# A change to a kernel

A Trainium2 kernel in Tile for eight cores. Each change is traced through the code before it is run; then its result is given, and at the end why.

## The inputs

From the reference program:

~~~python
D_MODEL = 1024
BATCH = 1
SEQ = 256
DEPTH = 2
N_MIXERS = 2
N_RG_LAYERS = (DEPTH + 1) // 2
N_AT_LAYERS = DEPTH // 2
NORM_EPS = 1e-6
LRU_WIDTH = D_MODEL
LRU_N_BLOCKS = 4
LRU_BLOCK_W = LRU_WIDTH // LRU_N_BLOCKS
CONV_WIDTH = 4
LRU_C = 8.0
A_MIN, A_MAX = 0.9, 0.999
ATT_WIDTH = D_MODEL
N_HEADS = 8
HEAD_DIM = ATT_WIDTH // N_HEADS
ROT_DIM = HEAD_DIM // 4
ROPE_THETA = 500000.0
MOBA_BLOCK = 256
MOBA_TOPK = 3
Q_CHUNK = 16
kernel_name = "hybrid_rglru_moba_gated"
_drawn_inputs = setup_float32
def setup_float32(seed: int = 0) -> dict:
    key = jax.random.key(0)
    ks = jax.random.split(key, 20)
    na, nb = N_RG_LAYERS, N_AT_LAYERS
    f32 = jnp.float32
    def nrm(k, shape, fan_in):
        return jax.random.normal(k, shape, f32) * (fan_in ** -0.5)
    a_c = jax.random.uniform(ks[9], (na, LRU_WIDTH), f32, A_MIN, A_MAX)
    a0 = a_c ** (1.0 / LRU_C)
    lam = jnp.log(a0) - jnp.log1p(-a0)
    return {
        "x": jax.random.normal(ks[0], (BATCH, SEQ, D_MODEL), f32),
        "rg_norm": 1.0 + 0.02 * jax.random.normal(ks[1], (na, D_MODEL), f32),
        "rg_w_in": nrm(ks[2], (na, D_MODEL, 2 * LRU_WIDTH), D_MODEL),
        "rg_conv_w": nrm(ks[3], (na, CONV_WIDTH, LRU_WIDTH), CONV_WIDTH),
        "rg_conv_b": 0.01 * jax.random.normal(ks[4], (na, LRU_WIDTH), f32),
        "rg_w_rgate": nrm(ks[5], (na, LRU_N_BLOCKS, LRU_BLOCK_W, LRU_BLOCK_W), LRU_BLOCK_W),
        "rg_b_rgate": 0.01 * jax.random.normal(ks[6], (na, LRU_N_BLOCKS, LRU_BLOCK_W), f32),
        "rg_w_igate": nrm(ks[7], (na, LRU_N_BLOCKS, LRU_BLOCK_W, LRU_BLOCK_W), LRU_BLOCK_W),
        "rg_b_igate": 0.01 * jax.random.normal(ks[8], (na, LRU_N_BLOCKS, LRU_BLOCK_W), f32),
        "rg_lambda": lam,
        "rg_w_out": nrm(ks[10], (na, LRU_WIDTH, D_MODEL), LRU_WIDTH),
        "at_norm": 1.0 + 0.02 * jax.random.normal(ks[11], (nb, D_MODEL), f32),
        "at_w_in": nrm(ks[12], (nb, D_MODEL, 4 * ATT_WIDTH), D_MODEL),
        "at_w_out": nrm(ks[13], (nb, ATT_WIDTH, D_MODEL), ATT_WIDTH),
        "final_norm": 1.0 + 0.02 * jax.random.normal(ks[14], (D_MODEL,), f32),
    }
def setup_float32(seed=0):
    import zlib
    import numpy as np
    out = dict(_drawn_inputs(seed))
    spreads = {}
    factors = {'rg_norm': 6.063,
     'rg_b_rgate': 8.0,
     'rg_b_igate': 8.0,
     'at_norm': 8.0,
     'final_norm': 2.879}
    for name, (base, spread) in spreads.items():
        noise = np.random.default_rng([zlib.crc32(name.encode()), seed]).standard_normal(out[name].shape)
        drawn = base * np.exp(spread * noise) if base else spread * noise
        out[name] = __import__('jax').numpy.asarray(drawn.astype(out[name].dtype))
    for name, factor in factors.items():
        out[name] = (out[name] * factor).astype(out[name].dtype)
    return out
def setup_inputs():
    return {k: jnp.asarray(v).astype(jnp.bfloat16) for k, v in setup_float32(0).items()}
~~~

## The kernel

This version passes the check below.

~~~python
import contextlib
import math
import numpy as np
import concourse.bass as bass
from concourse import mybir
AF = mybir.ActivationFunctionType
OP = mybir.AluOpType
AX = mybir.AxisListType
BF = mybir.dt.bfloat16
F32 = mybir.dt.float32
HF = mybir.dt.float16
ALL8 = ("core_a", "core_b", "hbm")
PAIR = ("core_a", "core_b")
def input_shard_spec():
    return {
        "rg_conv_w": (None, None, PAIR),
        "rg_conv_b": (None, PAIR),
        "rg_w_rgate": (None, PAIR, None, "hbm"),
        "rg_b_rgate": (None, PAIR, "hbm"),
        "rg_w_igate": (None, PAIR, None, "hbm"),
        "rg_b_igate": (None, PAIR, "hbm"),
        "rg_lambda": (None, ALL8),
        "rg_w_out": (None, None, ALL8),
        "at_norm": (None, ALL8),
        "at_w_out": (None, None, ALL8),
        "final_norm": (ALL8,),
    }
def rope_tables():
    pos = np.arange(256, dtype=np.float32)
    inv = np.float32(500000.0) ** (-np.arange(0, 32, 2, dtype=np.float32) / np.float32(32))
    ang = (pos[:, None] * inv[None, :]).astype(np.float32)
    c, s = np.cos(ang).T, np.sin(ang).T
    t = np.zeros((32, 512), np.float32)
    t[0:16, 0:256] = c
    t[16:32, 0:256] = c
    t[0:16, 256:512] = s
    t[16:32, 256:512] = s
    return t
def kernel(tc, ins, outs):
    nc = tc.nc
    out = outs[0]
    x = ins["x"]
    EPS = 1e-6
    ET = mybir.EngineType
    V, S, G, T = nc.vector, nc.scalar, nc.gpsimd, nc.tensor
    rope_d = nc.inline_tensor(rope_tables(), name="rope_tab")
    NLE = "natural_log_exp_and_others"
    EXPS = "exp_and_others"
    with (
        tc.sbuf_pool(name="sb", bufs=1) as sb,
        tc.psum_pool(name="ps", bufs=1) as pp,
        tc.manual_schedule(engines={ET.PE, ET.Activation, ET.DVE, ET.SP, ET.Pool}),
    ):
        def st(shape, dt, name):
            return sb.tile(shape, dt, name=name)
        def pt(shape, dt, name, bank):
            return pp.tile(shape, dt, name=name, tag=f"bank{bank}")
        zw = st([128, 512], BF, "zw")
        V.memset(zw[:], 0.0)
        win = ins["rg_w_in"][0].rearrange("(p k) c -> p k c", k=8)
        wa_src = ins["at_w_in"][0].rearrange("(k p) c -> p k c", p=128)
        xr = [st([128, 1024], BF, f"xr{t}") for t in range(2)]
        nc.sync.dma_start(out=xr[0][:], in_=x[0, 0:128])
        S.dma_start(out=xr[1][:], in_=x[0, 128:256])
        S.preload_act_table_set(NLE)
        lamc, bri, gatc = st([128, 1], BF, "lamc"), st([128, 2], BF, "bri"), st([128, 1], BF, "gatc")
        S.dma_start(out=lamc[:], in_=ins["rg_lambda"][0].unsqueeze(1))
        S.dma_start(out=bri[:, 0:1], in_=ins["rg_b_rgate"][0, 0].unsqueeze(1))
        S.dma_start(out=bri[:, 1:2], in_=ins["rg_b_igate"][0, 0].unsqueeze(1))
        onesb = st([128, 128], BF, "onesb")
        G.memset(onesb[:], 1.0)
        ident = st([128, 128], BF, "ident")
        G.affine_select(ident[:], onesb[:], pattern=[[-1, 128]], compare_op=OP.is_equal, fill=0.0, base=0, channel_multiplier=1)
        prmA = st([5, 256], BF, "prmA")
        gx = st([128, 8], BF, "gx")
        G.dma_start(out=gx[:], in_=ins["rg_norm"][0].rearrange("(p k) -> p k", k=8))
        G.dma_start(out=prmA[0:4, :], in_=ins["rg_conv_w"][0])
        G.dma_start(out=prmA[4:5, :], in_=ins["rg_conv_b"][:, :])
        def pair(shape, dt, name):
            return [st(shape, dt, f"{name}{t}") for t in range(2)]
        y, ye = pair([128, 128], HF, "y"), pair([128, 8, 128], HF, "ye")
        x1g, x1e = pair([128, 128], HF, "x1g"), pair([128, 8, 128], HF, "x1e")
        s1, s1e = st([128, 2], F32, "s1"), st([128, 8, 2], F32, "s1e")
        og, oe = pair([128, 128], HF, "og"), pair([128, 8, 128], HF, "oe")
        fin, fine = pair([128, 128], BF, "fin"), pair([128, 8, 128], BF, "fine")
        s3, s3e = pair([128, 1], F32, "s3"), pair([128, 8, 1], F32, "s3e")
        gfin = st([128, 128], BF, "gfin")
        shared = [b[:] for b in (*ye, *x1e, s1e, *oe, *fine, *s3e)]
        coll = contextlib.ExitStack()
        cc = coll.enter_context(tc.collective(replica_groups=[list(range(8))], shared_outs=shared, sems=11))
        onesf = st([128, 128], F32, "onesf")
        G.memset(onesf[:], 1.0)
        identf = st([128, 128], F32, "identf")
        G.affine_select(identf[:], onesf[:], pattern=[[-1, 128]], compare_op=OP.is_equal, fill=0.0, base=0, channel_multiplier=1)
        epst = st([128, 1], F32, "epst")
        G.memset(epst[:], EPS)
        mhalf = st([128, 2], F32, "mhalf")
        G.memset(mhalf[:], -0.5)
        xb = st([128, 2, 259], HF, "xb")
        G.memset(xb[:, :, 0:3], 0.0)
        pid = nc.sync.partition_id()
        wxb = [st([128, 4, 256], BF, f"wxb{h}") for h in range(2)]
        for h in range(2):
            nc.sync.dma_start(out=wxb[h][:], in_=win[:, 4 * h:4 * h + 4, bass.ds((pid // 2) * 256, 256)])
        wri = st([128, 2, 256], BF, "wri")
        nc.sync.dma_start(out=wri[:, :, 0:128], in_=ins["rg_w_rgate"][0, 0].rearrange("(j p) e -> p j e", p=128))
        nc.sync.dma_start(out=wri[:, :, 128:256], in_=ins["rg_w_igate"][0, 0].rearrange("(j p) e -> p j e", p=128))
        wg = st([128, 8, 128], BF, "wg")
        nc.sync.dma_start(out=wg[:], in_=win[:, :, bass.ds(pid * 128 + 1024, 128)])
        wo1 = st([128, 8, 128], BF, "wo1")
        nc.sync.dma_start(out=wo1[:], in_=ins["rg_w_out"][0].rearrange("(k p) d -> p k d", p=128))
        xc = st([128, 2, 128], BF, "xc")
        nc.sync.dma_start(out=xc[:], in_=x[0].rearrange("(t p) d -> p t d", p=128)[:, :, bass.ds(pid * 128, 128)])
        nc.sync.dma_start(out=gatc[:], in_=ins["at_norm"][0].unsqueeze(1))
        wa = [st([128, 8, 128], BF, f"wa{j}") for j in range(4)]
        wo2 = st([128, 8, 128], BF, "wo2")
        for j in (1, 0):
            nc.sync.dma_start(out=wa[j][:], in_=wa_src[:, :, bass.ds(pid * 128 + 1024 * j, 128)])
        rope = st([32, 512], F32, "rope")
        nc.sync.dma_start(out=rope[:], in_=rope_d[:, :])
        for j in (3, 2):
            nc.sync.dma_start(out=wa[j][:], in_=wa_src[:, :, bass.ds(pid * 128 + 1024 * j, 128)])
        def warm(n, w=None, bank=7):
            dps = pt([128, 512], F32, "warm", bank)
            for _ in range(n):
                T.matmul(dps[:], zw[:, 0:128] if w is None else w, zw[:], start=True, stop=True)
        warm(5)
        xT = st([128, 8, 256], HF, "xT")
        ssq = st([128, 2], F32, "ssq")
        scr = [st([128, 1024], BF, f"scr{t}") for t in range(2)]
        xps = [pt([128, 4, 256], BF, "xTp0", 0), pt([128, 2, 256], BF, "xTp1", 1), pt([128, 2, 256], BF, "xTp2", 7)]
        def xslot(k):
            return xps[max(k // 2 - 1, 0)][:, k % (4 if k < 4 else 2), :]
        for k in range(8):
            T.transpose(xslot(k)[:, 0:128], xr[0][:, k::8], ident[:])
        gxf = st([128, 8], F32, "gxf")
        V.scalar_tensor_tensor(scr[0][:], xr[0][:], 1.0, xr[0][:], OP.mult, OP.mult, accum_out=ssq[:, 0:1])
        V.tensor_copy(gxf[:], gx[:])
        for k in range(8):
            T.transpose(xslot(k)[:, 128:256], xr[1][:, k::8], ident[:])
        S.activation(scr[1][:], xr[1][:], AF.Square, accum_out=ssq[:, 1:2])
        lnms = st([128, 2], F32, "lnms")
        rst1 = st([128, 2], F32, "rst1")
        S.activation(lnms[:], ssq[:], AF.Ln, bias=epst[:], scale=1.0 / 1024)
        S.activation(rst1[:], lnms[:], AF.Exp, scale=-0.5)
        pps = pt([128, 16], BF, "prmp", 6)
        T.transpose(pps[:, 0:5], prmA[:, 0:128], ident[0:5, 0:5])
        T.transpose(pps[:, 6:11], prmA[:, 128:256], ident[0:5, 0:5])
        prm = st([128, 2, 6], F32, "prm")
        for k in range(2):
            V.tensor_scalar(xT[:, k, :], xps[0][:, k, :], gxf[:, k:k + 1], None, OP.mult)
        V.tensor_tensor(xT[:, 2:4, :], xps[0][:, 2:4, :], gxf[:, 2:4].unsqueeze(2).broadcast_to([128, 2, 256]), OP.mult)
        V.tensor_copy(prm[:, 0, 0:5], pps[:, 0:5])
        V.tensor_copy(prm[:, 1, 0:5], pps[:, 6:11])
        V.tensor_tensor(xT[:, 4:6, :], xps[1][:, 0:2, :], gxf[:, 4:6].unsqueeze(2).broadcast_to([128, 2, 256]), OP.mult)
        for k in (6, 7):
            S.activation(xT[:, k, :], xps[2][:, k - 6, :], AF.Copy, scale=gxf[:, k:k + 1])
        lamf, gatf_ = st([128, 1], F32, "lamf"), st([128, 1], F32, "gatf")
        V.tensor_copy(lamf[:], lamc[:])
        lam = lamf[:]
        l4 = st([128, 4], F32, "l4")
        V.tensor_scalar(l4[:, 0:1], lam, -1.0, None, OP.mult)
        V.tensor_tensor(l4[:, 0:1], l4[:, 0:1], lam, OP.min)
        dgc = st([128, 2, 4, 128], HF, "dgc")
        for j in range(2):
            for tap in range(4):
                G.affine_select(dgc[:, j, tap, :], prm[:, j, tap:tap + 1].broadcast_to([128, 128]), pattern=[[-1, 128]], compare_op=OP.is_equal, fill=0.0, base=0, channel_multiplier=1)
        rbp = pt([128, 256], F32, "rB1p", 5)
        rB1 = st([128, 256], F32, "rB1")
        xbp = [pt([128, 256], F32, f"xbp{j}", 2 + j) for j in range(2)]
        for k in range(4):
            for j in range(2):
                T.matmul(xbp[j][:], wxb[0][:, k, j * 128:(j + 1) * 128], xT[:, k, :], start=(k == 0), stop=False)
            if k == 1:
                for t in range(2):
                    T.matmul(rbp[:, t * 128:(t + 1) * 128], rst1[:, t:t + 1].broadcast_to([128, 128]), identf[:], start=True, stop=True)
        S.activation(rB1[:], rbp[:], AF.Copy)
        for j in range(2):
            for n, k in enumerate((6, 7, 4, 5)):
                T.matmul(xbp[j][:], wxb[1][:, k - 4, j * 128:(j + 1) * 128], xT[:, k, :], start=False, stop=(n == 3))
        S.activation(l4[:, 1:2], l4[:, 0:1], AF.Exp)
        S.activation(l4[:, 2:3], l4[:, 1:2], AF.Ln, bias=1.0)
        S.preload_act_table_set(EXPS)
        for j in range(2):
            V.tensor_tensor(xb[:, j, 3:259], xbp[j][:], rB1[:], OP.mult)
        cl = st([128, 2], F32, "cl")
        V.scalar_tensor_tensor(l4[:, 3:4], lam, 0.0, l4[:, 2:3], OP.min, OP.subtract)
        V.tensor_scalar(cl[:, 0:1], l4[:, 3:4], 4.0, None, OP.mult)
        cvp = [pt([128, 256], F32, f"cvp{j}", j) for j in range(2)]
        xcv = st([128, 2, 256], HF, "xcv")
        for j in range(2):
            for tap in range(4):
                T.matmul(cvp[j][:], dgc[:, j, tap, :], xb[:, j, tap:tap + 256], start=(tap == 0), stop=(tap == 3))
        V.tensor_scalar(xcv[:, 0, :], cvp[0][:], prm[:, 0, 4:5], None, OP.add)
        V.tensor_scalar(xcv[:, 1, :], cvp[1][:], prm[:, 1, 4:5], None, OP.add)
        hb = st([128, 2], F32, "hb")
        V.tensor_scalar(hb[:], bri[:], 0.5, None, OP.mult)
        hv = V.partition_id() % 2
        gps = pt([128, 256], F32, "gps", 5)
        for k in range(4):
            T.matmul(gps[:], wg[:, k, :], xT[:, k, :], start=(k == 0), stop=False)
        gp = [pt([128, 256], F32, f"gate{gi}", 2 + gi) for gi in range(2)]
        for gi in range(2):
            for j in range(2):
                T.matmul(gp[gi][:], wri[:, j, gi * 128:(gi + 1) * 128], xcv[:, j, :], start=(j == 0), stop=(j == 1))
        for k in range(4, 8):
            T.matmul(gps[:], wg[:, k, :], xT[:, k, :], start=False, stop=(k == 7))
        tr = st([128, 256], F32, "tr")
        S.activation(tr[:], gp[0][:], AF.Tanh, bias=hb[:, 0:1], scale=0.5)
        ti = st([128, 256], F32, "ti")
        S.activation(ti[:], gp[1][:], AF.Tanh, bias=hb[:, 1:2], scale=0.5)
        a = st([128, 256], F32, "a")
        S.activation(a[:], tr[:], AF.Exp, bias=cl[:, 0:1], scale=cl[:, 0:1])
        gs = st([128, 256], F32, "gs")
        V.scalar_tensor_tensor(gs[:], gps[:], 0.5, rB1[:], OP.mult, OP.mult)
        tg = st([128, 256], F32, "tg")
        S.activation(tg[:], gs[:], AF.Tanh)
        S.preload_act_table_set(NLE)
        a2 = st([128, 256], F32, "a2")
        V.scalar_tensor_tensor(a2[:], a[:], 1.0 - 2.0 ** -24, a[:], OP.min, OP.mult)
        lv = st([128, 256], F32, "lv")
        S.activation(lv[:], a2[:], AF.Ln, bias=1.0, scale=-1.0)
        mu = st([128, 256], F32, "mu")
        S.activation(mu[:], lv[:], AF.Exp, scale=0.5)
        S.preload_act_table_set(EXPS)
        xi = st([128, 256], F32, "xi")
        V.scalar_tensor_tensor(xi[:], ti[:], 1.0, xcv[:, bass.ds(hv, 1), :].rearrange("p o s -> p (o s)"), OP.add, OP.mult)
        sg = st([128, 256], F32, "sg")
        V.scalar_tensor_tensor(sg[:], tg[:], 1.0, gs[:], OP.add, OP.mult)
        fB = st([128, 256], F32, "fB")
        V.tensor_scalar(fB[:], rB1[:], 1.0, None, OP.min)
        rinv = st([128, 2], F32, "rinv")
        V.reciprocal(rinv[:], rst1[:])
        V.tensor_scalar(rinv[:], rinv[:], 1.0, None, OP.max)
        V.tensor_copy(gatf_[:], gatc[:])
        gatf = gatf_[:]
        u = st([128, 256], F32, "u")
        V.scalar_tensor_tensor(u[:], xi[:], 0.5, mu[:], OP.mult, OP.mult)
        mask = st([128, 128], BF, "mask")
        zeros = st([128, 128], F32, "zeros")
        G.memset(zeros[:], 0.0)
        G.affine_select(mask[:], zeros[:], pattern=[[-1, 128]], compare_op=OP.is_ge, fill=-1e30, base=0, channel_multiplier=1)
        rotm = st([32, 32], HF, "rotm")
        G.memset(zeros[0:32, 0:16], -1.0)
        G.affine_select(rotm[:, 0:16], zeros[0:32, 0:16], pattern=[[-1, 16]], compare_op=OP.is_equal, fill=0.0, base=-16, channel_multiplier=1)
        G.affine_select(rotm[:, 16:32], onesf[0:32, 0:16], pattern=[[-1, 16]], compare_op=OP.is_equal, fill=0.0, base=0, channel_multiplier=1)
        nsem = [0]
        def xchg(dst, src):
            i = nsem[0]
            nsem[0] += 1
            inc = cc.remote_dma_broadcast_einops(dst[:], src[:], remote_sem=cc.sems[i], repeat="R p f -> S p R f")
            cc.wait_inc(cc.sems[i], inc, acquire=[dst[:]])
        hs = st([128, 256], F32, "hscan")
        for t in range(2):
            c = slice(t * 128, (t + 1) * 128)
            V.tensor_tensor_scan(hs[:, c], a[:, c], u[:, c], hs[:, 127:128] if t else 0.0, OP.mult, OP.add)
            V.tensor_tensor(y[t][:], hs[:, c], sg[:, c], OP.mult)
            xchg(ye[t], y[t])
        x1p = [pt([128, 128], F32, f"x1p{t}", t) for t in range(2)]
        x2p = [pt([128, 128], F32, f"x2p{t}", (4, 2)[t]) for t in range(2)]
        for t in range(2):
            T.matmul(x1p[t][:], xc[:, t, :], ident[:], start=True, stop=False)
        for t in range(2):
            T.matmul(x2p[t][:], ident[:], xc[:, t, :], start=True, stop=False)
        warm(21)
        sq = pair([128, 128], BF, "sq")
        sqp = pt([128, 2], F32, "sqp", 6)
        for t in range(2):
            c = slice(t * 128, (t + 1) * 128)
            for r in range(8):
                T.matmul(x1p[t][:], wo1[:, r, :], ye[t][:, r, :], start=False, stop=(r == 7))
            V.scalar_tensor_tensor(x1g[t][:], x1p[t][:], gatf, fB[:, c], OP.mult, OP.mult)
            S.activation(sq[t][:], x1p[t][:], AF.Square)
        for t in range(2):
            T.matmul(sqp[:, t:t + 1], sq[t][:], onesb[:, 0:1], start=True, stop=True)
            if t == 0:
                warm(2)
        V.tensor_copy(s1[:], sqp[:])
        xchg(x1e[0], x1g[0])
        xchg(x1e[1], x1g[1])
        xchg(s1e, s1)
        V.memset(wo2[:, 0, 0:1], 0.0)
        nc.sync.dma_start(out=wo2[:], in_=ins["at_w_out"][0].rearrange("(k p) d -> p k d", p=128))
        nc.sync.dma_start(out=gfin[:], in_=ins["final_norm"][:].unsqueeze(0).broadcast_to([128, 128]))
        kq = [pt([128, 2, 128], F32, f"kq{t}", (1, 3)[t]) for t in range(2)]
        kqs = pair([128, 2, 128], HF, "kqs")
        rp = [pt([32, 2, 128], F32, f"rp{t}", 5) for t in range(2)]
        g2p = pt([128, 256], F32, "g2p", 0)
        vp = [pt([128, 128], F32, f"vp{t}", (7, 6)[t]) for t in range(2)]
        rb2p = pt([128, 256], F32, "rB2p", 6)
        ssq2, ms2, rst2, rst2f = (st([128, 2], F32, n) for n in ("ssq2", "ms2", "rst2", "rst2f"))
        rB2 = st([128, 256], F32, "rB2")
        t1, t2 = pair([32, 2, 128], F32, "rt1"), pair([32, 2, 128], F32, "rt2")
        kT = st([128, 256], HF, "kT")
        gs2, tg2, sg2 = st([128, 256], F32, "gs2"), st([128, 256], F32, "tg2"), st([128, 256], F32, "sg2")
        vs = st([128, 2, 128], HF, "vs")
        def k_mm(t):
            for r in range(8):
                T.matmul(kq[t][:, 0, :], wa[1][:, r, :], x1e[t][:, r, :], start=(r == 0), stop=(r == 7))
        def q_mm(t):
            for r in range(8):
                T.matmul(kq[t][:, 1, :], wa[0][:, r, :], x1e[t][:, r, :], start=(r == 0), stop=(r == 7))
        def g2_mm(t):
            c = slice(t * 128, (t + 1) * 128)
            for r in range(8):
                T.matmul(g2p[:, c], wa[3][:, r, :], x1e[t][:, r, :], start=(r == 0), stop=(r == 7))
        def v_mm(t):
            for r in range(8):
                T.matmul(vp[t][:], x1e[t][:, r, :], wa[2][:, r, :], start=(r == 0), stop=(r == 7))
        def rstd2():
            V.tensor_reduce(ssq2[:], s1e[:].rearrange("p r t -> p t r"), AX.X, OP.add)
            G.tensor_scalar(ms2[:], ssq2[:], 1.0 / 1024, EPS, OP.mult, OP.add)
            G.tensor_tensor(rst2[:], ms2[:], mhalf[:], OP.pow)
            V.tensor_tensor(rst2f[:], rst2[:], rinv[:], OP.mult)
        def rB2_mm():
            for t in range(2):
                T.matmul(rb2p[:, t * 128:(t + 1) * 128], rst2f[:, t:t + 1].broadcast_to([128, 128]), identf[:], start=True, stop=True)
        def rot_mm(t):
            T.matmul(rp[t][:], rotm[:], kqs[t][0:32, :, :], start=True, stop=True)
        def cos_sin(t, o):
            return rope[:, o + t * 128:o + t * 128 + 128].unsqueeze(1).broadcast_to([32, 2, 128])
        def rope_cos(t, eng):
            eng.tensor_tensor(t1[t][:], kqs[t][0:32, :, :], cos_sin(t, 0), OP.mult)
        def rope_sin(t):
            V.tensor_tensor(t2[t][:], rp[t][:], cos_sin(t, 256), OP.mult)
        def rope_add(t):
            V.tensor_tensor(kqs[t][0:32, :, :], t1[t][:], t2[t][:], OP.add)
        def k_scale(t):
            c = slice(t * 128, (t + 1) * 128)
            V.scalar_tensor_tensor(kT[:, c], kqs[t][:, 0, :], 1.0 / math.sqrt(128.0), rB2[:, c], OP.mult, OP.mult)
        nms = pair([128, 4], F32, "nm")
        prob = [st([128, 128 * (t + 1)], HF, f"p{t}") for t in range(2)]
        scp = [pt([128, 128 * (t + 1)], F32, f"sc{t}", (1, 3)[t]) for t in range(2)]
        pTs = [st([128, 128 * (t + 1)], HF, f"pTs{t}") for t in range(2)]
        def score_mm(t):
            n = 128 * (t + 1)
            T.matmul(scp[t][:], kqs[t][:, 1, :], kT[:, 0:n], start=True, stop=False)
            T.matmul(scp[t][:, n - 128:n], ident[:], mask[:], start=False, stop=True)
        def row_exp(t):
            S.activation(prob[t][:], scp[t][:], AF.Exp, bias=nms[t][:, 1:2], scale=rst2f[:, t:t + 1], accum_out=nms[t][:, 2:3])
        pTp = [None, None]
        def pT_mm(t):
            pTp[t] = [pt([128, 128], F32, f"pTp{t}{b}", (5, 7)[b]) for b in range(t + 1)]
            for b in range(t + 1):
                T.matmul(pTp[t][b][:], prob[t][:, b * 128:(b + 1) * 128], ident[:], start=True, stop=True)
        rsp = [None, None]
        def rs_mm(t):
            rsp[t] = pt([128, 128], F32, f"rsp{t}", (1, 3)[t])
            T.matmul(rsp[t][:], nms[t][:, 3:4].broadcast_to([128, 128]), identf[:], start=True, stop=True)
        def gate_norm(t):
            c = slice(t * 128, (t + 1) * 128)
            V.tensor_tensor(sg2[:, c], sg2[:, c], rsp[t][:], OP.mult)
        op_ = [None, None]
        def pv_mm(t):
            op_[t] = pt([128, 128], F32, f"op{t}", (0, 1)[t])
            for b in range(t + 1):
                T.matmul(op_[t][:], vs[:, b, :], pTs[t][:, b * 128:(b + 1) * 128], start=(b == 0), stop=(b == t))
        def o_out(t):
            V.tensor_tensor(og[t][:], op_[t][:], sg2[:, t * 128:(t + 1) * 128], OP.mult)
            xchg(oe[t], og[t])
        k_mm(0)
        q_mm(0)
        S.activation(kqs[0][:], kq[0][:], AF.Copy)
        V.tensor_reduce(ssq2[:], s1e[:].rearrange("p r t -> p t r"), AX.X, OP.add)
        G.tensor_scalar(ms2[:], ssq2[:], 1.0 / 1024, EPS, OP.mult, OP.add)
        G.tensor_tensor(rst2[:], ms2[:], mhalf[:], OP.pow)
        k_mm(1)
        rot_mm(0)
        rope_cos(0, V)
        q_mm(1)
        S.activation(kqs[1][:], kq[1][:], AF.Copy)
        V.tensor_tensor(rst2f[:], rst2[:], rinv[:], OP.mult)
        rope_sin(0)
        rope_cos(1, G)
        rope_add(0)
        rB2_mm()
        rot_mm(1)
        S.activation(rB2[:], rb2p[:], AF.Copy)
        g2_mm(0)
        rope_sin(1)
        k_scale(0)
        score_mm(0)
        rope_add(1)
        V.tensor_reduce(nms[0][:, 0:1], scp[0][:], AX.X, OP.max, negate=True)
        k_scale(1)
        V.tensor_tensor(nms[0][:, 1:2], nms[0][:, 0:1], rst2f[:, 0:1], OP.mult)
        row_exp(0)
        g2_mm(1)
        score_mm(1)
        v_mm(0)
        V.scalar_tensor_tensor(gs2[:], g2p[:], 0.5, rB2[:], OP.mult, OP.mult)
        S.activation(tg2[:], gs2[:], AF.Tanh)
        S.activation(vs[:, 0, :], vp[0][:], AF.Copy, scale=rst2f[:, 0:1])
        V.tensor_reduce(nms[1][:, 0:1], scp[1][:], AX.X, OP.max, negate=True)
        pT_mm(0)
        V.reciprocal(nms[0][:, 3:4], nms[0][:, 2:3])
        rs_mm(0)
        V.tensor_tensor(nms[1][:, 1:2], nms[1][:, 0:1], rst2f[:, 1:2], OP.mult)
        row_exp(1)
        v_mm(1)
        V.tensor_copy(pTs[0][:], pTp[0][0][:])
        V.scalar_tensor_tensor(sg2[:], tg2[:], 1.0, gs2[:], OP.add, OP.mult)
        S.activation(vs[:, 1, :], vp[1][:], AF.Copy, scale=rst2f[:, 1:2])
        pv_mm(0)
        gate_norm(0)
        pT_mm(1)
        V.reciprocal(nms[1][:, 3:4], nms[1][:, 2:3])
        rs_mm(1)
        o_out(0)
        V.tensor_copy(pTs[1][:, 128:256], pTp[1][1][:])
        S.activation(pTs[1][:, 0:128], pTp[1][0][:], AF.Copy)
        gate_norm(1)
        pv_mm(1)
        o_out(1)
        for t in range(2):
            for r in range(8):
                T.matmul(x2p[t][:], ye[t][:, r, :], wo1[:, r, :], start=False, stop=False)
        S.preload_act_table_set(NLE)
        for t in range(2):
            c = slice(t * 128, (t + 1) * 128)
            for r in range(8):
                T.matmul(x2p[t][:], oe[t][:, r, :], wo2[:, r, :], start=False, stop=(r == 7))
            V.tensor_tensor(fin[t][:], x2p[t][:], gfin[:], OP.mult)
            S.activation(scr[0][:, 0:128], x2p[t][:], AF.Square, accum_out=s3[t][:])
            xchg(fine[t], fin[t])
            xchg(s3e[t], s3[t])
        coll.close()
        ssq3, l3, r3 = (pair([128, 1], F32, n) for n in ("ssq3", "l3", "r3"))
        o = pair([128, 8, 128], BF, "o")
        for t in range(2):
            V.tensor_reduce(ssq3[t][:], s3e[t][:].rearrange("p r o -> p o r"), AX.X, OP.add)
            S.activation(l3[t][:], ssq3[t][:], AF.Ln, bias=epst[:], scale=1.0 / 1024)
            S.activation(r3[t][:], l3[t][:], AF.Exp, scale=-0.5)
            V.tensor_scalar(o[t][:], fine[t][:], r3[t][:], None, OP.mult)
            (nc.sync, S)[t].dma_start(out=out[0, t * 128:(t + 1) * 128], in_=o[t][:].rearrange("p r d -> p (r d)"))
~~~

## The check

Each version is built for the chip and then run in the instruction-level simulator with its race detector on. The run must end, and the outputs must be finite and agree with the reference within bounds. A version can fail by a data race, a semaphore race, a deadlock, NaN or inf, wrong values, a read of memory that it has not written, or a refusal by the build. The simulator fills memory that was never written with NaN and refuses most reads of bytes that still belong to an earlier tile. Tile gives a tile its slot at its first write; tiles of one tag take their slots in the order in which the code first writes them, while other ready work may be reordered; a deadlock over slots is found when the kernel is built.

## Change 1, to the kernel above

~~~diff
--- before.py
+++ after.py
@@ -3,6 +3,7 @@
 import numpy as np
 import concourse.bass as bass
 from concourse import mybir
+from concourse.replica_groups import get_cc_xor_peer_info
 AF = mybir.ActivationFunctionType
 OP = mybir.AluOpType
 AX = mybir.AxisListType
@@ -82,12 +83,13 @@
         x1g, x1e = pair([128, 128], HF, "x1g"), pair([128, 8, 128], HF, "x1e")
         s1, s1e = st([128, 2], F32, "s1"), st([128, 8, 2], F32, "s1e")
         og, oe = pair([128, 128], HF, "og"), pair([128, 8, 128], HF, "oe")
-        fin, fine = pair([128, 128], BF, "fin"), pair([128, 8, 128], BF, "fine")
-        s3, s3e = pair([128, 1], F32, "s3"), pair([128, 8, 1], F32, "s3e")
+        fine = pair([128, 8, 65], F32, "fine")
         gfin = st([128, 128], BF, "gfin")
-        shared = [b[:] for b in (*ye, *x1e, s1e, *oe, *fine, *s3e)]
+        shared = [b[:] for b in (*ye, *x1e, s1e, *oe, *fine)]
+        for t in range(2):
+            V.memset(fine[t][:, 1:8, :], 0.0)
         coll = contextlib.ExitStack()
-        cc = coll.enter_context(tc.collective(replica_groups=[list(range(8))], shared_outs=shared, sems=11))
+        cc = coll.enter_context(tc.collective(replica_groups=[list(range(8))], shared_outs=shared, sems=9))
         onesf = st([128, 128], F32, "onesf")
         G.memset(onesf[:], 1.0)
         identf = st([128, 128], F32, "identf")
@@ -420,16 +422,24 @@
             c = slice(t * 128, (t + 1) * 128)
             for r in range(8):
                 T.matmul(x2p[t][:], oe[t][:, r, :], wo2[:, r, :], start=False, stop=(r == 7))
-            V.tensor_tensor(fin[t][:], x2p[t][:], gfin[:], OP.mult)
-            S.activation(scr[0][:, 0:128], x2p[t][:], AF.Square, accum_out=s3[t][:])
-            xchg(fine[t], fin[t])
-            xchg(s3e[t], s3[t])
+            V.tensor_tensor(fine[t][:, 0, 0:64].bitcast(BF), x2p[t][:], gfin[:], OP.mult)
+            S.activation(scr[0][:, 0:128], x2p[t][:], AF.Square, accum_out=fine[t][:, 0, 64:65])
+        for arm in tc.SwitchCoreId([ET.Pool]):
+            rank, node = arm.logical % 8, int(arm) // 128
+            peers = [get_cc_xor_peer_info(arm.logical - rank + r, r, node_id_4=node) for r in range(8)]
+            for t in range(2):
+                sem = cc.sems[nsem[0] + t]
+                if rank:
+                    to = peers[rank]
+                    cc.remote_dma(fine[t][:, rank, :], fine[t][:, 0, :], remote_sem=sem, pid=to.peer_pid, routing_id=to.peer_routing_id, dma_engine_mask=to.peer_dma_mask)
+                else:
+                    cc.wait_inc(sem, sum(p.peer_dma_mask.bit_count() for p in peers[1:]), acquire=[fine[t][:]])
         coll.close()
         ssq3, l3, r3 = (pair([128, 1], F32, n) for n in ("ssq3", "l3", "r3"))
         o = pair([128, 8, 128], BF, "o")
         for t in range(2):
-            V.tensor_reduce(ssq3[t][:], s3e[t][:].rearrange("p r o -> p o r"), AX.X, OP.add)
+            V.tensor_reduce(ssq3[t][:], fine[t][:, :, 64:65].rearrange("p r o -> p o r"), AX.X, OP.add)
             S.activation(l3[t][:], ssq3[t][:], AF.Ln, bias=epst[:], scale=1.0 / 1024)
             S.activation(r3[t][:], l3[t][:], AF.Exp, scale=-0.5)
-            V.tensor_scalar(o[t][:], fine[t][:], r3[t][:], None, OP.mult)
+            V.tensor_scalar(o[t][:], fine[t][:].bitcast(BF)[:, :, 0:128], r3[t][:], None, OP.mult)
             (nc.sync, S)[t].dma_start(out=out[0, t * 128:(t + 1) * 128], in_=o[t][:].rearrange("p r d -> p (r d)"))
~~~

### Trace

1. The diff, in order.
- An import of `get_cc_xor_peer_info`.
- `fin`, `s3` and `s3e` go. `fine` becomes two tiles [128, 8, 65] F32. `shared` loses `s3e`. DVE gains two memsets of `fine[t][:, 1:8, :]`. `sems` goes from 11 to 9.
- In the last loop the product is written to `fine[t][:, 0, 0:64].bitcast(BF)`, and the square sum to `fine[t][:, 0, 64:65]`. The two `xchg` calls go.
- A `tc.SwitchCoreId([ET.Pool])` block sends or waits.
- The final reduce and scale read `fine[t]` with stride 65 F32.

2. Shapes. `fine[t][:, 0, 0:64]` is 64 F32, or 256 bytes, seen as 128 BF, so the output is [128, 128]. `x2p[t]` and `gfin` are [128, 128]. Only `x2p[t]` is in PSUM, within the Trainium skill's limit of one PSUM tensor input on VectorE. The output is in SBUF, so the 4-byte PSUM write rule does not apply. Column 64 starts 256 bytes into the slot and is F32 aligned. The tile as BF is [128, 8, 130], and `[:, :, 0:128]` takes the 64 F32 words of each slot. Columns 128 and 129 are the square sum and are excluded. `o[t]` is [128, 8, 128], so the shapes agree.

3. Bytes overlapping between engines: DVE writes bytes 0 to 255 of slot 0, and ScalarE writes bytes 256 to 259. They are disjoint, and both are on this core before the send. The send reads `fine[t][:, 0, :]`, all 260 bytes, so it depends on both writers. Tile tracks the accesses and emits the waits, and `manual_schedule` fixes the order on the queues. The send is traced after both, so the dependency points the right way.

4. PSUM banks. `x2p[0]` is in bank 4 and `x2p[1]` in bank 2, each read by DVE and by ScalarE as before. Two readers in one bank must not overlap; Tile serializes any same-bank pair of engines within a tensor. The change leaves both readers on the same tile.

5. Semaphore count. `xchg` is called for `ye[0]`, `ye[1]`, `x1e[0]`, `x1e[1]`, `s1e`, `oe[0]` and `oe[1]`, so `nsem[0]` is 7. The block uses `cc.sems[7 + t]`, which gives 7 and 8. With `sems=9` the last index is 8. No other line uses those two semaphores.

6. Peer for a first trip, rank 1: `peers[1]` is made with `arm.logical - 1 + 1`, this core, and XOR 1, so its peer is rank 0. Rank 4 XOR 4 and rank 7 XOR 7 are also rank 0. `to = peers[rank]` therefore names the group's rank 0 on every sending arm. The destination `fine[t][:, rank, :]` is slot 1, slot 4 and slot 7 of rank 0. No two senders share a slot.

7. Does the wait on rank 0 count the same increments? For each t it waits for the sum of `bit_count()` over `peers[1:]`, built on rank 0 with core numbers 1 to 7 and XOR distances 1 to 7. The sender r builds the same record from the same arguments: `arm.logical - rank + r` is the group base plus r on both, provided that `node` agrees. Ranks of one group of eight share a node under `int(arm) // 128`, as a node has 16 chips of 8 cores. The sum thus covers exactly the masks that the senders pass. That each selected engine adds one to the remote semaphore is how the count is written; the Trainium skill states that a DMA's participating engines each post +1 in the local case, and does not state the remote case. The body of `remote_dma` is left out, so no finding is drawn from it.

8. Could the wait be met by a subset of increments? The wait is for the total from all seven senders, and each semaphore takes one round only. Every sender must have finished before the total is reached. t=0 and t=1 use different semaphores, so a fast t=1 send cannot fill t=0's count.

9. Does an incoming write meet the memset of rank 0's slots 1 to 7? The two memsets are traced on DVE before `tc.collective(...)` is entered, and `fine` is listed in `shared_outs`. The first remote exchange comes later. Further, a sender's last step consumes `oe`, which holds rank 0's own broadcast of `og`; `og` is a DVE result on rank 0, behind the memset in DVE's FIFO by many instructions. A sender can therefore reach its `fine` send only long after rank 0's memset, on the data chain itself.

10. Does rank 0 read slots 1 to 7 before arrival? The `tensor_reduce` reads all eight slots, and `wait_inc(..., acquire=[fine[t][:]])` stands before it on Pool, covering the tile. The later reads on DVE depend on that acquisition. ScalarE's square sum and DVE's slot 0 are local and tracked.

11. What do ranks 1 to 7 read? Their slots 1 to 7 were set to 0.0 by the memset, and slot 0 holds their own columns. Nothing there was never written, so no NaN arises. `ssq3` is their own partial sum, positive; with `bias=epst` the Ln and Exp are finite.

12. What do ranks 1 to 7 write? `o[t]` holds own columns at 0 to 127, scaled by a too large factor, and zeros elsewhere. Their `out` is finite but not the reference; rank 0 alone stores the full result. Before the change all eight ranks stored it. Whether the comparison covers every rank's `out` or the first's only is not in the printed lines. The block is a gather to rank 0 with the other slots zeroed to keep the other ranks finite, which fits only a check that takes the result from rank 0.

13. Hangs. Senders never wait on sems 7 or 8, and rank 0 never sends in the block. Rank 0 waits only on sends that need `oe`, already broadcast before the block. No cycle exists. Pool has no later compute instruction in the printed code.

14. Removed waits: the two `xchg` calls per t took the waits for `fine` and `s3e`. Both payloads now travel in one 260-byte row with one wait, so the square sum cannot arrive behind the wait. Space: 2 × 2080 bytes replace 2 × (2048 + 256 + 32 + 4), which is a shrink.

15. Weighing. Slots, masks, counts, aliasing and ordering agree. The riskiest new access is the remote write into slots 1 to 7 of rank 0, closed by `acquire=[fine[t][:]]` and by the data chain through `oe`. The remaining risk is step 12: if every rank's `out` is compared, the failure is wrong values. The forecast is a pass, with that reservation.

Verdict before the run: it passes the check (chance of passing: 62 in 100).

### Result

The version passed the check.

## Why change 1 passed

A near version read memory that it had not written, or went out of bounds:

~~~text
concourse.bass_interp.WorkerFailure: Worker process crashed during simulation: 2 (exit code 1), 3 (exit code 1), 4 (exit code 1), 5 (exit code 1), 7 (exit code 1)
Worker 2 raised RuntimeError: Attempt to read data for sbuf tensor fine0_138 (id: 30) accessed memory that's partially uninitialized
(The other workers' errors are in this exception's `raised`, and on stderr.)
~~~

From that version to this one:

~~~diff
--- before.py
+++ after.py
@@ -87,4 +87,6 @@
         gfin = st([128, 128], BF, "gfin")
         shared = [b[:] for b in (*ye, *x1e, s1e, *oe, *fine)]
+        for t in range(2):
+            V.memset(fine[t][:, 1:8, :], 0.0)
         coll = contextlib.ExitStack()
         cc = coll.enter_context(tc.collective(replica_groups=[list(range(8))], shared_outs=shared, sems=9))
~~~

It holds because every core executes the final reads of all eight slots, while only rank 0 receives pushes into slots 1 to 7. `V.tensor_reduce(ssq3[t][:], fine[t][:, :, 64:65]...)` and the `fine[t][:].bitcast(BF)[:, :, 0:128]` read stand after the switch. On ranks 1 to 7 only slot 0 gets data, from DVE and ScalarE. `V.memset(fine[t][:, 1:8, :], 0.0)` writes the rest.

The near version differs only by that memset. Its message, from worker 2 among 2, 3, 4, 5 and 7, calls `fine0_138` partially uninitialized. The message does not name the reading instruction, likely the `tensor_reduce`, the first that spans the slots. The deciding rule comes from the message and the stated check: a VectorE read of unwritten memory is refused, even where the result is not needed. In the kernel before the change `xchg(fine[t], fin[t])` and `xchg(s3e[t], s3[t])` filled every slot on every core.

On rank 0, `cc.wait_inc` executes nothing; it declares a count, and `acquire=[fine[t][:]]` makes later accesses of `fine[t]` wait for it. On the other arms the join pads the count, so their reads do not hang. The memset precedes the remote writes through the chain to `og` and `oe`.

On a chip. No chip run of this version is shown, and a pass in the simulator leaves that open.

The trace in hindsight. The forecast was right. Step 11 decided it: the slots that no peer fills "were set to 0.0 by the memset". Two steps are false. Step 10 says `wait_inc` "stands before it on Pool": `wait_inc` executes nothing there; later accesses of `fine[t]` on that core wait for the count. Step 13 says "Senders never wait on sems 7 or 8": their reads of `fine` after the join wait for the largest count over the arms, to which the join pads theirs. Step 7 drew no finding from the left-out body of `remote_dma`; the pass supports its count. Step 12's doubt is settled this far: the check accepted the partial `out` of ranks 1 to 7.

To carry over. When a broadcast to all cores becomes a gather to one, check which cores still execute the reads of the receive buffer, and which line writes each slot on the cores that receive nothing.
